# A change to a kernel

A Trainium2 kernel in raw Bass. Each change is traced through the code before it is run; then its result is given, and at the end why.

## The inputs

From the reference program:

~~~python
D_MODEL = 1024
BATCH = 1
SEQ = 1024
DEPTH = 2
GRID_W = 64
RET_HEADS = 4
RET_DK = 128
RET_DV = 128
RET_CHUNK = 128
NA_HEADS = 8
NA_DH = 64
NA_KH = 8
NA_KW = 16
GQA_HEADS = 8
GQA_KV_HEADS = 2
GQA_DH = 64
Q_BLOCK = 128
ROPE_THETA = 10000.0
RMS_EPS = 1e-6
LN_EPS = 1e-5
RET_W = RET_HEADS * RET_DV
NA_W = NA_HEADS * NA_DH
GQA_W = GQA_HEADS * GQA_DH
GQA_KV_W = GQA_KV_HEADS * GQA_DH
IN_SEGMENTS = (
    ("ret_q", RET_HEADS * RET_DK, False),
    ("ret_k", RET_HEADS * RET_DK, False),
    ("ret_v", RET_W, True),
    ("ret_z", RET_W, False),
    ("na_q", NA_W, False),
    ("na_k", NA_W, False),
    ("na_v", NA_W, True),
    ("na_z", NA_W, False),
    ("gqa_q", GQA_W, False),
    ("gqa_k", GQA_KV_W, False),
    ("gqa_v", GQA_KV_W, True),
    ("gqa_z", GQA_W, False),
    ("gate_a", D_MODEL, False),
    ("gate_b", D_MODEL, False),
    ("gate_c", D_MODEL, False),
)
D_IN = sum(s for _, s, _ in IN_SEGMENTS)
def setup_inputs(seed: int = 0) -> dict:
    key = jax.random.key(seed)
    ks = jax.random.split(key, 16)
    beta = (8.0 * DEPTH) ** -0.25
    x = jax.random.normal(ks[0], (BATCH, SEQ, D_MODEL), jnp.float32)
    seg_keys = jax.random.split(ks[1], len(IN_SEGMENTS))
    parts = [_dense(sk, (DEPTH, D_MODEL, size), D_MODEL, beta if is_v else 1.0)
             for sk, (_, size, is_v) in zip(seg_keys, IN_SEGMENTS)]
    w_in = jnp.concatenate(parts, axis=-1)
    eps = 2.0 ** (-5.0 - jnp.arange(RET_HEADS, dtype=jnp.float32))
    theta0 = jnp.log((1.0 - eps) / eps)
    ret_theta_fwd = theta0[None] + 0.1 * jax.random.normal(ks[2], (DEPTH, RET_HEADS), jnp.float32)
    ret_theta_bwd = theta0[None] + 0.1 * jax.random.normal(ks[3], (DEPTH, RET_HEADS), jnp.float32)
    ret_gn_gain = 1.0 + 0.02 * jax.random.normal(ks[4], (DEPTH, RET_W), jnp.float32)
    na_rpb = 0.02 * jax.random.normal(ks[5], (DEPTH, NA_HEADS, 2 * NA_KH - 1, 2 * NA_KW - 1), jnp.float32)
    gqa_q_norm = 1.0 + 0.02 * jax.random.normal(ks[6], (DEPTH, GQA_DH), jnp.float32)
    gqa_k_norm = 1.0 + 0.02 * jax.random.normal(ks[7], (DEPTH, GQA_DH), jnp.float32)
    w_branch_a = _dense(ks[8], (DEPTH, RET_W, D_MODEL), RET_W, beta)
    w_branch_b = _dense(ks[9], (DEPTH, NA_W, D_MODEL), NA_W, beta)
    w_branch_c = _dense(ks[10], (DEPTH, GQA_W, D_MODEL), GQA_W, beta)
    w_out = _dense(ks[11], (DEPTH, D_MODEL, D_MODEL), D_MODEL, beta)
    ln_gain = 1.0 + 0.02 * jax.random.normal(ks[12], (DEPTH, D_MODEL), jnp.float32)
    ln_bias = 0.02 * jax.random.normal(ks[13], (DEPTH, D_MODEL), jnp.float32)
    return {"x": x, "w_in": w_in, "ret_theta_fwd": ret_theta_fwd, "ret_theta_bwd": ret_theta_bwd,
            "ret_gn_gain": ret_gn_gain, "na_rpb": na_rpb, "gqa_q_norm": gqa_q_norm,
            "gqa_k_norm": gqa_k_norm, "w_branch_a": w_branch_a, "w_branch_b": w_branch_b,
            "w_branch_c": w_branch_c, "w_out": w_out, "ln_gain": ln_gain, "ln_bias": ln_bias}
def setup_inputs(seed=0):
    import zlib
    import numpy as np
    out = dict(_drawn_inputs(seed))
    spreads = {}
    factors = {'ret_theta_fwd': 22.408,
     'ret_gn_gain': 21.75,
     'na_rpb': 36.422,
     'gqa_q_norm': 8.0,
     'gqa_k_norm': 8.0,
     'w_branch_b': 8.0,
     'w_branch_c': 8.0}
    for name, (base, spread) in spreads.items():
        noise = np.random.default_rng([zlib.crc32(name.encode()), seed]).standard_normal(out[name].shape)
        drawn = base * np.exp(spread * noise) if base else spread * noise
        out[name] = __import__('jax').numpy.asarray(drawn.astype(out[name].dtype))
    for name, factor in factors.items():
        out[name] = (out[name] * factor).astype(out[name].dtype)
    return out
~~~

## The kernel

This version passes the check below. Parts that the changes do not touch are left out, as marked.

~~~python
import math
from contextlib import ExitStack
import concourse.bass as bass
from concourse import mybir
F32 = mybir.dt.float32
F32R = mybir.dt.float32r
BF16 = mybir.dt.bfloat16
ALU = mybir.AluOpType
ACT = mybir.ActivationFunctionType
AX = mybir.AxisListType
P = 128
BANK = 512
D_MODEL, SEQ, DEPTH = 1024, 1024, 2
NT = SEQ // P
NF = D_MODEL // P
GRID_W, NA_KH, NA_KW, NA_HEADS, DH = 64, 8, 16, 8, 64
RET_HEADS, DK, CHUNK = 4, 128, 128
KV_HEADS = 2
BR = 512
NB = BR // P
RPB_H, RPB_W = 2 * NA_KH - 1, 2 * NA_KW - 1
PAD_W = 2 * GRID_W - 1
REL_ROWS = 14
NEG = -1.0e30
ALPHA = (2.0 * DEPTH) ** 0.25
LN_EPS, RMS_EPS = 1e-5, 1e-6
RING = 4
COL, _at = {}, 0
for _name, _size in (("rq", 512), ("rk", 512), ("rv", 512), ("rz", 512), ("nq", 512), ("nk", 512), ("nv", 512),
                     ("nz", 512), ("cq", 512), ("ckv", 256), ("cz", 512), ("ga", 1024), ("gb", 1024), ("gc", 1024)):
    COL[_name] = _at
    _at += _size
BLOCKS = []
def _block(name, weight, col, ncol, kt, reader):
    BLOCKS.append((name, weight, col, ncol, kt, reader))
def _branch_end(m, z, gate, wb):
    _block(z, "w_in", COL[z], 512, NF, "act")
    for f in range(2):
        _block(f"{gate}{f}", "w_in", COL[gate] + f * BANK, BANK, NF, "act")
        _block(f"{wb}{f}", wb, f * BANK, BANK, NB, "dve")
for _n in ("nq", "nk", "nv"):
    _block(_n, "w_in", COL[_n], 512, NF, "act")
_branch_end(0, "nz", "gb", "w_b")
for _n in ("rq", "rk", "rv"):
    _block(_n, "w_in", COL[_n], 512, NF, "act")
_branch_end(1, "rz", "ga", "w_a")
_block("cq", "w_in", COL["cq"], 512, NF, "act")
_block("ckv", "w_in", COL["ckv"], 256, NF, "act")
_branch_end(2, "cz", "gc", "w_c")
for _f in range(2):
    _block(f"out{_f}", "w_out", _f * BANK, BANK, NF, "dve")
INDEX = {b[0]: i for i, b in enumerate(BLOCKS)}
CHUNKS = [(i, k) for i, b in enumerate(BLOCKS) for k in range(b[4])]
FIRST_CHUNK = [sum(b[4] for b in BLOCKS[:i]) for i in range(len(BLOCKS) + 1)]
def reads_before(block, reader):
    return 8 * sum(b[5] == reader for b in BLOCKS[:block])
BRANCH = (("nz", "gb", "w_b"), ("rz", "ga", "w_a"), ("cz", "gc", "w_c"))
TURN_X, TURN_O, TURN_Y = 0, (8, 16, 24), 32
TURNS = 40
def na_keys(qt):
    i = qt
    first = min(max(2 * i - NA_KH // 2, 0), SEQ // GRID_W - NA_KH)
    rows = NA_KH + (1 if 2 <= i <= NT - 3 else 0)
    return first * GRID_W, rows * GRID_W, first - 2 * i + NA_KH - 1 - 1
class Steps:
    def __init__(self, eng, sem):
        self.eng, self.sem, self.n = eng, sem, 0
    def done(self, ins):
        self.n += 1
        ins.then_inc(self.sem, 1)
    def wait(self):
        self.eng.wait_ge(self.sem, self.n)
def hybrid_encoder(nc, x, w_in, theta_f, theta_b, gn_gain, rpb, q_norm, k_norm, w_a, w_b, w_c, w_out,
                   ln_g, ln_b, c_ident, c_rope, c_axial, c_pos, c_edge, c_band, out):
    xcur = nc.dram_tensor("xcur", (SEQ, D_MODEL), F32, kind="Internal").ap()
    ysum = nc.dram_tensor("ysum", (SEQ, D_MODEL), F32, kind="Internal").ap()
    skew = nc.dram_tensor("skew", (DEPTH, NA_HEADS * RPB_H, GRID_W * PAD_W), F32, kind="Internal").ap()
# ... lines 78 to 83 left out
    with ExitStack() as ctx:
        def sb(name, shape, dt=F32):
            return ctx.enter_context(nc.sbuf_tensor(name, shape, dt))
        def sem(name):
            return ctx.enter_context(nc.semaphore(name))
# ... lines 89 to 94 left out
        work = sb("work", [P, 3 * NB * SEQ + 9472])
        ident = sb("ident", [P, P])
# ... lines 97 to 99 left out
        ps = ctx.enter_context(nc.psum_tensor("ps", [P, 8 * BANK], F32))
        def bank(u, n=1):
            return ps[:, u * BANK:(u + n) * BANK]
        LEN = NB * SEQ
        buf_a = work[:, 0:LEN].rearrange("p (c s) -> p c s", c=NB)
        buf_b = work[:, LEN:2 * LEN].rearrange("p (c s) -> p c s", c=NB)
        buf_c = work[:, 2 * LEN:3 * LEN].rearrange("p (c s) -> p c s", c=NB)
        REST = 3 * LEN
        def rest(a, n):
            return work[:, REST + a:REST + a + n]
        def rowtile(buf, t):
            return buf[:, :, t * P:(t + 1) * P]
        def heads64(buf, t):
            return rowtile(buf, t).rearrange("p c (g d) -> p c g d", d=DH)
        used = [0]
        def take(n):
            used[0] += n
            return small[:, used[0] - n:used[0]]
# ... lines 118 to 129 left out
        rstd = take(80)
        sumsq = take(80)
# ... lines 132 to 147 left out
        read_act = sem("read_act")
# ... lines 149 to 152 left out
        gated = sem("gated")
# ... lines 154 to 158 left out
        attn = []
# ... lines 160 to 182 left out
        ss_made = sem("ss_made")
        rms_made = sem("rms_made")
        kst_made = sem("kst_made")
        kt_full = sem("kt_full")
        kt_read = sem("kt_read")
# ... lines 188 to 195 left out
        dve_step = sem("dve_step")
# ... lines 197 to 222 left out
        g_p = [rest(0, 1024), rest(1024, 1024)]
        g_pt = [rest(2048, 1024), rest(3072, 1024)]
        q_stage = [rest(4096 + 1024 * s, 1024).rearrange("p (h w d) -> p h w d", h=8, w=2) for s in range(2)]
        k_stage = rest(6144, BANK)
        g_tmp = [rest(6656, 640), rest(7296, 640)]
        axial = rest(7936, 512).rearrange("p (t w d) -> p t w d", t=NT, w=2)
        qk_gain = rest(8448, 128)
        ckv = work[:, LEN:LEN + NT * 256].rearrange("p (t n) -> p t n", t=NT)
        k_stack = oT[:, 0]
# ... lines 232 to 235 left out
        def _(pe):
            def product(b):
                name, _, _, ncol, kt, _ = BLOCKS[b]
                by_channel = name in ("nq", "nk")
                for k in range(kt):
                    n = FIRST_CHUNK[b] + k
                    pe.wait_ge(w_ready, n + 1)
                    s = n % RING
                    for u in range(8):
                        if k == 0:
                            bank_free(b, u)
                        if by_channel:
                            c, half = u // 2, u % 2
                            tok = slice(half * BANK, (half + 1) * BANK)
                            cols = slice(c * P, (c + 1) * P)
                            dst = bank(u)
                            pe.matmul(dst, w_hi[:, s, cols], xT_hi[:, k, tok], start=k == 0, stop=False)
                            pe.matmul(dst, w_hi[:, s, cols], xT_lo[:, k, tok], start=False, stop=False)
                            mm = pe.matmul(dst, w_lo[:, s, cols], xT_hi[:, k, tok], start=False, stop=k == kt - 1)
                        else:
                            tok = slice(u * P, (u + 1) * P)
                            if name[:2] == "w_":
                                hi, lo = oT[:, 0, k, tok], oT[:, 1, k, tok]
                            else:
                                hi, lo = xT_hi[:, k, tok], xT_lo[:, k, tok]
                            dst = bank(u)[:, 0:ncol]
                            pe.matmul(dst, hi, w_hi[:, s, 0:ncol], start=k == 0, stop=False)
                            pe.matmul(dst, hi, w_lo[:, s, 0:ncol], start=False, stop=False)
                            mm = pe.matmul(dst, lo, w_hi[:, s, 0:ncol], start=False, stop=k == kt - 1)
                        if k == kt - 1:
                            mm.then_inc(bank_full, 1)
                    if k < kt - 1:
                        mm.then_inc(w_used, 1)
            def banks_read(b):
                if reads_before(b, "act"):
                    pe.wait_ge(read_act, reads_before(b, "act"))
                if reads_before(b, "dve"):
                    pe.wait_ge(read_dve, reads_before(b, "dve"))
            def bank_free(b, u):
                name = BLOCKS[b][0]
                if name in ("nz", "cz", "rz", "nq", "out0"):
                    return
                prev = BLOCKS[b - 1]
                which = read_act if prev[5] == "act" else read_dve
                pe.wait_ge(which, reads_before(b - 1, prev[5]) + u + 1)
            def turn(first, width, source_ready, source):
                for t in range(NT):
                    source_ready(t)
                    if t >= 4:
                        pe.wait_ge(turn_lo, first + t - 3)
                    dst = bank(2 * (t % 4), 2)
                    for f in range(width):
                        mm = pe.transpose(dst[:, f * P:(f + 1) * P], source(t, f), ident[:])
                    mm.then_inc(turn_full, 1)
            def branch_end(m):
                z, gate, wb = BRANCH[m]
                product(INDEX[z])
                banks_read(INDEX[z] + 1)
                turn(TURN_O[m], NB, lambda t: pe.wait_ge(gated, 8 * m + t + 1), lambda t, f: buf_a[:, f, t * P:(t + 1) * P])
                for f in range(2):
                    if f == 0:
                        pe.wait_ge(turn_lo, TURN_O[m] + NT)
                    product(INDEX[f"{gate}{f}"])
                    product(INDEX[f"{wb}{f}"])
            def attention(a, scores, n_keys, v_tile, before_pv):
                sig = attn[a]
                events = [0]
                turned_at = {}
                def s_step(i):
                    scores(i)
                def t_step(i):
                    pe.wait_ge(sig["p_ready"], i + 1)
                    if events[0]:
                        pe.wait_ge(sig["pt_act"], events[0])
                        pe.wait_ge(sig["pt_dve"], events[0])
                    probs = (na_p, g_p)[a][i % 2]
                    n = n_keys(i)
                    for j in range((n + P - 1) // P):
                        w = min(P, n - j * P)
                        mm = pe.transpose(bank(4, 2)[0:w, j * P:(j + 1) * P], probs[:, j * P:j * P + w], ident[:])
                    mm.then_inc(sig["pt_full"], 1)
                    events[0] += 1
                    turned_at[i] = events[0]
                def q_step(qt):
                    pe.wait_ge(sig["q_staged"], qt + 1)
                    if events[0]:
                        pe.wait_ge(sig["pt_act"], events[0])
                        pe.wait_ge(sig["pt_dve"], events[0])
                    for h in range(8):
                        mm = pe.transpose(bank(4, 2)[:, h * P:(h + 1) * P],
                                          q_stage[qt % 2][:, h].rearrange("p w d -> p (w d)"), ident[:])
                    mm.then_inc(sig["pt_full"], 1)
                    events[0] += 1
                    q_turned[qt] = events[0]
                def v_step(i):
                    qt, h = i // 8, i % 8
                    pe.wait_ge(sig["pt_act"], turned_at[i])
                    pe.wait_ge(sig["pt_dve"], turned_at[i])
                    if h == 0 and qt >= 2:
                        pe.wait_ge(sig["o_norm"], qt - 1)
                    turned = (na_pt, g_pt)[a][i % 2]
                    n = n_keys(i)
                    steps = (n + P - 1) // P
                    for j in range(steps):
                        w = min(P, n - j * P)
                        probs = na_pt_tail[0:w] if w < P else turned[:, j * P:(j + 1) * P]
                        mm = pe.matmul(bank(6 + qt % 2)[:, h * DH:(h + 1) * DH], probs, v_tile(i, j)[0:w],
                                       start=j == 0, stop=j == steps - 1)
                    mm.then_inc(sig["pv_done"], 1)
                if a == 1:
                    q_step(0)
                s_step(0)
                s_step(1)
                for i in range(64):
                    t_step(i)
                    if a == 1 and i % 8 == 4 and i // 8 + 1 < NT:
                        q_step(i // 8 + 1)
                    if i + 2 < 64:
                        s_step(i + 2)
                    if i >= 1:
                        v_step(i - 1)
                v_step(63)
# ... lines 358 to 388 left out
            def retention():
                for c in range(NT):
                    pe.wait_ge(v_weighted, c + 1)
                    if c == 0:
                        pe.wait_ge(qk_roped, 2 * NT)
                    if c >= 2:
                        pe.wait_ge(kvf_read, c - 1)
                        pe.wait_ge(kvb_read, c - 1)
                    dst = bank(2 * (c % 2), 2).rearrange("p (h w e) -> p h w e", h=RET_HEADS, w=2)
                    for h in range(RET_HEADS):
                        mm = pe.matmul(dst[:, h], buf_b[:, h, c * P:(c + 1) * P], v_w[c % 2][:, :, h], start=True, stop=True)
                    mm.then_inc(kv_full, 1)
                for c in range(NT):
                    if c == 0:
                        pe.wait_ge(kvf_read, NT)
                        pe.wait_ge(kvb_read, NT)
                    else:
                        pe.wait_ge(rt_read, 2 * c)
                    for h in range(RET_HEADS):
                        pe.transpose(bank(0)[:, h * P:(h + 1) * P], buf_b[:, h, c * P:(c + 1) * P], ident[:])
                    for h in range(RET_HEADS):
                        mm = pe.transpose(bank(1)[:, h * P:(h + 1) * P], buf_a[:, h, c * P:(c + 1) * P], ident[:])
                    mm.then_inc(rt_full, 1)
                    pe.wait_ge(rt_read, 2 * c + 2)
                    if c >= 1:
                        pe.wait_ge(rs_ready, c)
                    for h in range(RET_HEADS):
                        mm = pe.matmul(bank(2)[:, h * P:(h + 1) * P], kT_c[:, h], qT_c[:, h], start=True, stop=True)
                    mm.then_inc(rs_full, 1)
                    if c == 0:
                        pe.wait_ge(states_made, 1)
                    else:
                        pe.wait_ge(rx_read, c)
                    dst = bank(4, 2).rearrange("p (h w e) -> p h w e", h=RET_HEADS, w=2)
                    for h in range(RET_HEADS):
                        if c == 0:
                            pe.matmul(dst[:, h, 1], qT_c[:, h], st_all[:, 7, h], start=True, stop=True)
                        elif c == NT - 1:
                            pe.matmul(dst[:, h, 0], qT_c[:, h], st_all[:, c - 1, h], start=True, stop=True)
                        else:
                            pe.matmul(dst[:, h], qT_c[:, h], st_all[:, c - 1:c + 8:8, h], start=True, stop=True)
                    pe.wait_ge(rs_ready, c + 1)
                    if c >= 1:
                        pe.wait_ge(ro_copied, c)
                    for h in range(RET_HEADS):
                        mm = pe.matmul(bank(6)[:, h * P:(h + 1) * P], sT_c[:, h * P:(h + 1) * P],
                                       buf_c[:, h, c * P:(c + 1) * P], start=True, stop=True)
                    mm.then_inc(ro_full, 1)
            pe.wait_ge(prep_landed, 16)
            pe.wait_ge(consts_made, 4)
            with pe.Fori(0, DEPTH) as layer:
                turn(TURN_X, NF, lambda t: pe.wait_ge(x_landed[t], 16), lambda t, f: rest_x[:, t, f * P:(f + 1) * P])
                pe.wait_ge(turn_lo, NT)
                for name in ("nq", "nk", "nv"):
                    product(INDEX[name])
                banks_read(INDEX["nv"] + 1)
                attention(0, na_scores, lambda i: na_keys(i // 8)[1],
                          lambda i, j: buf_c[:, (i % 8) // 2, (na_keys(i // 8)[0] // P + j) * P + (i % 2) * DH:
                                             (na_keys(i // 8)[0] // P + j) * P + (i % 2) * DH + DH], None)
                pe.wait_ge(attn[0]["o_norm"], NT)
                branch_end(0)
                for name in ("rq", "rk", "rv"):
                    product(INDEX[name])
                banks_read(INDEX["rv"] + 1)
                retention()
                pe.wait_ge(rx_read, NT)
                branch_end(1)
                for name in ("cq", "ckv"):
                    product(INDEX[name])
                banks_read(INDEX["ckv"] + 1)
                for t in range(NT):
                    pe.wait_ge(kst_made, t + 1)
                    if t >= 1:
                        pe.wait_ge(kt_read, t)
                    for g in range(4):
                        mm = pe.transpose(bank(0)[:, g * P:(g + 1) * P], k_stage[:, g * P:(g + 1) * P], ident[:])
                    mm.then_inc(kt_full, 1)
                pe.wait_ge(kt_read, NT)
                attention(1, gqa_scores, lambda i: SEQ,
                          lambda i, j: ckv[:, j, P + ((i % 8) // 4) * DH:P + ((i % 8) // 4) * DH + DH], None)
                pe.wait_ge(attn[1]["o_norm"], NT)
                branch_end(2)
                banks_read(INDEX["out0"])
                turn(TURN_Y, NF, lambda t: pe.wait_ge(y_part, 40 + t + 1), lambda t, f: rest_x[:, t, f * P:(f + 1) * P])
                pe.wait_ge(turn_lo, TURNS)
                for f in range(2):
# ... lines 475 to 478 left out
        def _(act):
            step = Steps(act, act_step)
            def read_block(name, dst, func=ACT.Copy, scale=1.0):
                b = INDEX[name]
                ncol = BLOCKS[b][3]
                for u in range(8):
                    act.wait_ge(bank_full, 8 * b + u + 1)
                    act.activation(dst(u), bank(u)[:, 0:ncol], func, scale=scale).then_inc(read_act, 1)
            def rows(buf):
                return lambda u: rowtile(buf, u)
            def turn_reads(first, width, dst):
                for t in range(NT):
                    act.wait_ge(turn_full, first + t + 1)
                    for half in range(width // 4):
                        ins = act.activation(dst[:, 4 * half:4 * half + 4, t * P:(t + 1) * P],
                                             bank(2 * (t % 4) + half).rearrange("p (f s) -> p f s", f=4), ACT.Copy)
                    ins.then_inc(turn_hi, 1)
            def branch_end(m):
                z, gate, wb = BRANCH[m]
                read_block(z, rows(buf_b), ACT.Silu)
                turn_reads(TURN_O[m], NB, oT[:, 0])
                for f in range(2):
                    b = INDEX[f"{gate}{f}"]
                    for u in range(8):
                        act.wait_ge(bank_full, 8 * b + u + 1)
                        if f == 1:
                            act.wait_ge(y_part, 16 * m + u + 1)
                        act.activation(rowtile(buf_c, u), bank(u), ACT.Sigmoid).then_inc(read_act, 1)
            def attention(a, n_keys):
                sig = attn[a]
                events = [0]
                def exps(i):
                    act.wait_ge(sig["neg_max"], i + 1)
                    if a == 0:
                        src = na_p[i % 2][:, 0:n_keys(i)]
                    else:
                        src = bank(2 * (i % 2), 2)
                        if i >= 2:
                            act.wait_ge(sig["pt_full"], turned_at[i - 2])
                    act.activation((na_p, g_p)[a][i % 2][:, 0:n_keys(i)], src, ACT.Exp, bias=neg_max[:, i % 2:i % 2 + 1],
                                   accum_out=row_sum[:, i:i + 1]).then_inc(sig["p_ready"], 1)
                def q_read(qt):
                    events[0] += 1
                    act.wait_ge(sig["pt_full"], events[0])
                    act.activation(q_stack[qt % 2][:, 0:4], bank(4).rearrange("p (h q) -> p h q", h=4),
                                   ACT.Copy).then_inc(sig["pt_act"], 1)
                turned_at = {}
                if a == 1:
                    q_read(0)
                exps(0)
                exps(1)
                for i in range(64):
                    events[0] += 1
                    turned_at[i] = events[0]
                    act.wait_ge(sig["pt_full"], events[0])
                    if i >= 2:
                        act.wait_ge(sig["pv_done"], i - 1)
                    act.activation((na_pt, g_pt)[a][i % 2][:, 0:BANK], bank(4), ACT.Copy).then_inc(sig["pt_act"], 1)
                    if a == 1 and i % 8 == 4 and i // 8 + 1 < NT:
                        q_read(i // 8 + 1)
                    if i + 2 < 64:
                        exps(i + 2)
# ... lines 541 to 548 left out
            with act.Fori(0, DEPTH) as layer:
# ... lines 550 to 584 left out
                act.wait_ge(y_part, 32)
                read_block("cq", rows(buf_a))
                read_block("ckv", lambda u: ckv[:, u])
                for t in range(NT):
                    act.wait_ge(kt_full, t + 1)
                    act.activation(k_stack[:, :, t * P:(t + 1) * P], bank(0).rearrange("p (g s) -> p g s", g=4),
                                   ACT.Copy).then_inc(kt_read, 1)
                attention(1, lambda i: SEQ)
                branch_end(2)
# ... lines 594 to 597 left out
        def _(dve):
            step = Steps(dve, dve_step)
            def turn_reads(first, width, dst, hi):
                for t in range(NT):
                    dve.wait_ge(turn_hi, first + t + 1)
                    for half in range(width // 4):
                        cols = (slice(None), slice(4 * half, 4 * half + 4), slice(t * P, (t + 1) * P))
                        ins = dve.tensor_tensor(dst[cols], bank(2 * (t % 4) + half).rearrange("p (f s) -> p f s", f=4),
                                                hi[cols].bitcast(F32), ALU.subtract)
                    ins.then_inc(turn_lo, 1)
            def branch_end(m):
                z, gate, wb = BRANCH[m]
                zb = reads_before(INDEX[z], "act")
                for t in range(NT):
                    dve.wait_ge(read_act, zb + t + 1)
                    dve.tensor_tensor(rowtile(buf_a, t), rowtile(buf_a, t), rowtile(buf_b, t), ALU.mult).then_inc(gated, 1)
                turn_reads(TURN_O[m], NB, oT[:, 1], oT[:, 0])
                for f in range(2):
                    b = INDEX[f"{wb}{f}"]
                    gates = reads_before(INDEX[f"{gate}{f}"], "act")
                    for u in range(8):
                        dve.wait_ge(bank_full, 8 * b + u + 1)
                        dve.wait_ge(read_act, gates + u + 1)
                        y = rest_x[:, u, f * BANK:(f + 1) * BANK]
                        y4 = y.rearrange("p (c s) -> p c s", c=4)
                        g = dve.tensor_tensor(y4, bank(u).rearrange("p (c s) -> p c s", c=4), rowtile(buf_c, u), ALU.mult)
                        g.then_inc(read_dve, 1)
                        if m == 0:
                            dve.wait_ge(read_dve, reads_before(b, "dve") + u + 1)
                            dve.sem_inc(y_part, 1)
                        else:
                            dve.wait_ge(read_dve, reads_before(b, "dve") + u + 1)
                            dve.wait_ge(yprev_landed, 16 * (2 * (m - 1) + f + 1))
                            dve.tensor_tensor(y, y, yprev[:, u], ALU.add).then_inc(y_part, 1)
            yprev = work[:, LEN:2 * LEN].rearrange("p (t n) -> p t n", t=NT)
            def attention(a, row_max, n_keys, before):
                sig = attn[a]
                events = [0]
                def q_read(qt):
                    events[0] += 1
                    dve.wait_ge(sig["pt_full"], events[0])
                    dve.tensor_copy(q_stack[qt % 2][:, 4:8], bank(5).rearrange("p (h q) -> p h q", h=4))\
                       .then_inc(sig["pt_dve"], 1)
                def normalise(qt):
                    dve.wait_ge(sig["pv_done"], 8 * qt + 8)
                    step.done(dve.reciprocal(inv_sum, row_sum[:, 8 * qt:8 * qt + 8]))
                    step.wait()
                    dve.tensor_tensor(heads64(buf_a, qt), bank(6 + qt % 2).rearrange("p (c g d) -> p c g d", c=4, g=2),
                                      inv_sum.rearrange("p (c g) -> p c g", g=2).unsqueeze(3).to_broadcast([P, 4, 2, DH]),
                                      ALU.mult).then_inc(sig["o_norm"], 1)
                turned_at = {}
                if a == 1:
                    before(0)
                    q_read(0)
                    before(1)
                row_max(0, turned_at)
                row_max(1, turned_at)
                for i in range(64):
                    events[0] += 1
                    turned_at[i] = events[0]
                    dve.wait_ge(sig["pt_full"], events[0])
                    if a == 1:
                        if i >= 2:
                            dve.wait_ge(sig["pv_done"], i - 1)
                        dve.tensor_copy(g_pt[i % 2][:, BANK:2 * BANK], bank(5)).then_inc(sig["pt_dve"], 1)
                    elif n_keys(i) > BANK:
                        dve.wait_ge(sig["pv_done"], i)
                        dve.tensor_copy(na_pt_tail[0:64], bank(5)[0:64, 0:P]).then_inc(sig["pt_dve"], 1)
                    else:
                        dve.sem_inc(sig["pt_dve"], 1)
                    if a == 1 and i % 8 == 4 and i // 8 + 1 < NT:
                        q_read(i // 8 + 1)
                        if i // 8 + 2 < NT:
                            before(i // 8 + 2)
                    if i + 2 < 64:
                        row_max(i + 2, turned_at)
                    if i >= 1 and (i - 1) % 8 == 7:
                        normalise((i - 1) // 8)
                normalise(NT - 1)
            def na_max(i, turned_at):
                sig, (qt, h) = attn[0], (i // 8, i % 8)
                _, n, first = na_keys(qt)
                dve.wait_ge(sig["s_full"], i + 1)
                if i >= 2:
                    dve.wait_ge(sig["pt_full"], turned_at[i - 2])
                bias = bias_tab[:, h, first:first + n // GRID_W].rearrange("p j c -> p (j c)")
                step.done(dve.tensor_tensor_reduce(na_p[i % 2][:, 0:n], bank(2 * (i % 2), 2)[:, 0:n], bias, 1.0, -3.0e38,
                                                   ALU.add, ALU.max, neg_max_raw[:, i % 2:i % 2 + 1]))
                step.wait()
                dve.tensor_scalar(neg_max[:, i % 2:i % 2 + 1], neg_max_raw[:, i % 2:i % 2 + 1], -1.0, None, ALU.mult)\
                   .then_inc(sig["neg_max"], 1)
# ... lines 689 to 723 left out
            def retention():
# ... lines 725 to 787 left out
                var = moments.rearrange("p (k w) -> p k w", w=2)[:, :, 1]
                dve.tensor_scalar(rstd[:, 0:32], var, LN_EPS, None, ALU.add).then_inc(gn_var, 1)
                dve.wait_ge(gn_rstd, 1)
                dve.wait_ge(gain_landed, 16)
# ... lines 792 to 815 left out
                    step.done(ins)
                step.wait()
                dve.sem_inc(kvf_read, 1)
            def rms_rope(x4, n_heads, t, r, gain, post):
                m1 = g_tmp[0][:, 0:n_heads * DH].rearrange("p (h d) -> p h d", d=DH)
                m2 = g_tmp[1][:, 0:n_heads * DH].rearrange("p (h d) -> p h d", d=DH)
                c = n_heads // 2
                m1_4 = m1.rearrange("p (c g) d -> p c g d", g=2)
                step.done(dve.tensor_tensor(m1_4, x4, r.rearrange("p (c g) -> p c g", g=2).unsqueeze(3)
                                            .to_broadcast([P, c, 2, DH]), ALU.mult))
                step.wait()
                step.done(dve.tensor_tensor(m1, m1, gain.unsqueeze(1).to_broadcast([P, n_heads, DH]), ALU.mult))
                step.wait()
                sin = axial[:, t, 1].unsqueeze(1).to_broadcast([P, n_heads, 32])
                dve.tensor_tensor(m2[:, :, 0:32], m1[:, :, 32:64], sin, ALU.mult)
                step.done(dve.tensor_tensor(m2[:, :, 32:64], m1[:, :, 0:32], sin, ALU.mult))
                step.wait()
                m1w = m1.rearrange("p h (w d) -> p (h w) d", w=2)
                step.done(dve.tensor_tensor(m1w, m1w, axial[:, t, 0].unsqueeze(1).to_broadcast([P, 2 * n_heads, 32]),
                                            ALU.mult))
                step.wait()
                m2_4 = m2.rearrange("p (c g) d -> p c g d", g=2)
                dve.tensor_tensor(x4[:, :, :, 0:32], m1_4[:, :, :, 0:32], m2_4[:, :, :, 0:32], ALU.subtract)
                step.done(dve.tensor_tensor(x4[:, :, :, 32:64], m1_4[:, :, :, 32:64], m2_4[:, :, :, 32:64], ALU.add))
                step.wait()
            def k4(t):
                return ckv[:, t, 0:P].rearrange("p (c g d) -> p c g d", c=1, g=2)
            def gqa_prepare():
                dve.wait_ge(gqa_consts, 16 * 3)
                base = reads_before(INDEX["cq"], "act")
                for t in range(NT):
                    dve.wait_ge(read_act, base + t + 1)
                    sq = g_tmp[0][:, 0:512].rearrange("p (c g d) -> p c g d", c=4, g=2)
                    step.done(dve.tensor_tensor(sq, heads64(buf_a, t), heads64(buf_a, t), ALU.mult))
                    step.wait()
                    step.done(dve.tensor_reduce(sumsq[:, 8 * t:8 * t + 8], g_tmp[0][:, 0:512].rearrange("p (h d) -> p h d", d=DH),
                                                AX.X, ALU.add))
                    step.wait()
                base += 8
                for t in range(NT):
                    dve.wait_ge(read_act, base + t + 1)
                    sq = g_tmp[0][:, 0:128]
                    step.done(dve.tensor_tensor(sq, ckv[:, t, 0:P], ckv[:, t, 0:P], ALU.mult))
                    step.wait()
                    step.done(dve.tensor_reduce(sumsq[:, 64 + 2 * t:66 + 2 * t], sq.rearrange("p (h d) -> p h d", d=DH),
                                                AX.X, ALU.add))
                    step.wait()
                dve.tensor_scalar(sumsq[:, 0:80], sumsq[:, 0:80], 1.0 / DH, RMS_EPS, ALU.mult, ALU.add).then_inc(ss_made, 1)
                dve.wait_ge(rms_made, 1)
                for t in range(NT):
                    rms_rope(k4(t), 2, t, rstd[:, 64 + 2 * t:66 + 2 * t], qk_gain[:, DH:2 * DH], None)
                    if t >= 1:
                        dve.wait_ge(kt_full, t)
                    st = k_stage.rearrange("p (g w b d) -> p g w b d", g=2, w=2, b=2)
                    kk = ckv[:, t, 0:P].rearrange("p (g d) -> p g d", g=2)
                    for b in range(2):
                        ins = dve.tensor_copy(st[:, :, 0, b].bitcast(F32R), kk)
                    step.done(ins)
                    step.wait()
                    for b in range(2):
                        ins = dve.tensor_tensor(st[:, :, 1, b], kk, st[:, :, 0, b], ALU.subtract)
                    ins.then_inc(kst_made, 1)
                for t in range(NT):
                    rms_rope(heads64(buf_a, t), 8, t, rstd[:, 8 * t:8 * t + 8], qk_gain[:, 0:DH], None)
            def stage_q(qt):
                st = q_stage[qt % 2].rearrange("p (c g) w d -> p c g w d", g=2)
                q = heads64(buf_a, qt)
                for g in range(2):
                    ins = dve.tensor_scalar(st[:, :, g, 0].bitcast(F32R), q[:, :, g], DH ** -0.5, None, ALU.mult)
                step.done(ins)
                step.wait()
                for g in range(2):
                    ins = dve.scalar_tensor_tensor(out=st[:, :, g, 1], in0=q[:, :, g], scalar=DH ** -0.5, in1=st[:, :, g, 0],
                                                   op0=ALU.mult, op1=ALU.subtract)
                ins.then_inc(attn[1]["q_staged"], 1)
            def out_project():
                b = INDEX["out0"]
# ... lines 893 to 950 left out
        def _(pool):
            pad = work[0:NA_HEADS * RPB_H, 0:2 * PAD_W].rearrange("p (l w) -> p l w", l=2)
            pool.memset(pad, NEG).then_inc(pad_made, 1)
            pool.memset(half_neg, -0.5).then_inc(consts_made, 1)
            pool.memset(row_neg[:], NEG).then_inc(consts_made, 1)
            pool.memset(row_pick[:], 0.0).then_inc(pad_made, 1)
            pool.wait_ge(pad_made, 2)
            pool.memset(row_pick[:, 0, 0:64], 1.0).then_inc(consts_made, 1)
            pool.memset(row_pick[:, 1, 64:P], 1.0).then_inc(consts_made, 1)
            pool.wait_ge(consts_made, 4)
            step = Steps(pool, pool_step)
            def split(first, last):
                for n in range(first, last):
                    s, ncol = n % RING, BLOCKS[CHUNKS[n][0]][3]
                    pool.wait_ge(w_landed[s], 16 * (n // RING + 1))
                    if n >= RING:
                        wait_used(n - RING)
                    step.done(pool.tensor_scalar(w_hi[:, s, 0:ncol], w_raw[:, s, 0:ncol], 1.0, 1.0, ALU.mult, ALU.mult))
                    step.wait()
                    pool.tensor_tensor(w_lo[:, s, 0:ncol], w_raw[:, s, 0:ncol], w_hi[:, s, 0:ncol].bitcast(F32), ALU.subtract)\
                        .then_inc(w_ready, 1)
            def wait_used(n):
                b, k = CHUNKS[n]
                if k == BLOCKS[b][4] - 1:
                    pool.wait_ge(bank_full, 8 * b + 8)
                else:
                    pool.wait_ge(w_used, n - b + 1)
            def power(dst, src):
                return pool.tensor_tensor(dst, src, half_neg.to_broadcast(list(src.shape)), ALU.pow)
            with pool.Fori(0, DEPTH) as layer:
                step.n = 0
                split(0, FIRST_CHUNK[INDEX["rz"]] + 4)
                pool.wait_ge(gn_var, 1)
                power(rstd[:, 0:32], rstd[:, 0:32]).then_inc(gn_rstd, 1)
                split(FIRST_CHUNK[INDEX["rz"]] + 4, FIRST_CHUNK[INDEX["cz"]])
                pool.wait_ge(ss_made, 1)
                power(rstd[:, 0:80], sumsq[:, 0:80]).then_inc(rms_made, 1)
                split(FIRST_CHUNK[INDEX["cz"]], len(CHUNKS))
                for t in range(NT):
                    pool.wait_ge(ln_var, t + 1)
                    power(rstd[:, t:t + 1], rstd[:, t:t + 1]).then_inc(ln_rstd, 1)
                    if t >= 1:
                        pool.wait_ge(ln_scaled, t)
                        pool.tensor_tensor(x_res[:, t - 1], x_res[:, t - 1], ln_rows[:, 1], ALU.add).then_inc(ln_done, 1)
                pool.wait_ge(ln_scaled, NT)
                pool.tensor_tensor(x_res[:, NT - 1], x_res[:, NT - 1], ln_rows[:, 1], ALU.add).then_inc(ln_done, 1)
                pool.sem_inc(layer_end, 1)
                pool.wait_ge(layer_go, layer + 1)
        @block.sync
        def _(sp):
            sp.dma_start(xcur, x[0]).then_inc(xcur_copied, 16)
            sp.dma_start(ident[:], c_ident).then_inc(prep_landed, 16)
            pad = work[0:NA_HEADS * RPB_H, 0:2 * PAD_W].rearrange("p (l w) -> p l w", l=2)
            sp.wait_ge(pad_made, 1)
# ... lines 1005 to 1025 left out
                def at(name):
                    return FIRST_CHUNK[INDEX[name]]
# ... lines 1028 to 1049 left out
                def spill(m, f):
                    sp.wait_ge(y_part, 16 * m + 8 * f + 8)
                    sp.dma_start(ysum_tiles[:, :, f * BANK:(f + 1) * BANK], rest_x[:, :, f * BANK:(f + 1) * BANK])\
                      .then_inc(y_spilled, 16)
# ... lines 1054 to 1098 left out
_INS = ["x", "w_in", "ret_theta_fwd", "ret_theta_bwd", "ret_gn_gain", "na_rpb", "gqa_q_norm", "gqa_k_norm",
# ... lines 1100 to 1110 left out
    def tiles(a):
        both = np.stack([np.cos(a), np.sin(a)], 1).astype(f)
        return np.ascontiguousarray(both.reshape(NT, P, -1).transpose(1, 0, 2).reshape(P, -1))
# ... lines 1114 to 1124 left out
def kernel(**inputs):
# ... lines 1126 to 1132 left out
    for name, a in given.items():
        arrays[f"in_{name}"] = a
        args.append(nc.dram_tensor(f"in_{name}", a.shape, mybir.dt.from_np(a.dtype), kind="ExternalInput").ap())
    args.append(nc.dram_tensor("out_0", (1, SEQ, D_MODEL), F32, kind="ExternalOutput").ap())
# ... lines 1137 to 1140 left out
~~~

## The check

Each version is built for the chip and then run in the instruction-level simulator with its race detector on. The run must end, and the outputs must be finite and agree with the reference within bounds. A version can fail by a data race, a semaphore race, a deadlock, NaN or inf, wrong values, a read of memory that it has not written, or a refusal by the build. The simulator fills memory that was never written with NaN and refuses most reads of bytes that still belong to an earlier tile.

## Change 1, to the kernel above

~~~diff
--- before.py
+++ after.py
@@ -33,20 +33,19 @@
 BLOCKS = []
 def _block(name, weight, col, ncol, kt, reader):
     BLOCKS.append((name, weight, col, ncol, kt, reader))
-def _branch_end(m, z, gate, wb):
-    _block(z, "w_in", COL[z], 512, NF, "act")
+def _project(*names):
+    for n in names:
+        _block(n, "w_in", COL[n], 256 if n == "ckv" else 512, NF, "act")
+def _merge(gate, wb):
     for f in range(2):
         _block(f"{gate}{f}", "w_in", COL[gate] + f * BANK, BANK, NF, "act")
         _block(f"{wb}{f}", wb, f * BANK, BANK, NB, "dve")
-for _n in ("nq", "nk", "nv"):
-    _block(_n, "w_in", COL[_n], 512, NF, "act")
-_branch_end(0, "nz", "gb", "w_b")
-for _n in ("rq", "rk", "rv"):
-    _block(_n, "w_in", COL[_n], 512, NF, "act")
-_branch_end(1, "rz", "ga", "w_a")
-_block("cq", "w_in", COL["cq"], 512, NF, "act")
-_block("ckv", "w_in", COL["ckv"], 256, NF, "act")
-_branch_end(2, "cz", "gc", "w_c")
+_project("nq", "nk", "nv", "nz")
+_merge("gb", "w_b")
+_project("rq", "rk", "rv", "rz")
+_merge("ga", "w_a")
+_project("cq", "ckv", "cz")
+_merge("gc", "w_c")
 for _f in range(2):
     _block(f"out{_f}", "w_out", _f * BANK, BANK, NF, "dve")
 INDEX = {b[0]: i for i, b in enumerate(BLOCKS)}
@@ -223,7 +222,7 @@
         g_p = [rest(0, 1024), rest(1024, 1024)]
         g_pt = [rest(2048, 1024), rest(3072, 1024)]
         q_stage = [rest(4096 + 1024 * s, 1024).rearrange("p (h w d) -> p h w d", h=8, w=2) for s in range(2)]
-        k_stage = rest(6144, BANK)
+        k_stage = rest(0, NT * BANK).rearrange("p (t s) -> p t s", t=NT)
         g_tmp = [rest(6656, 640), rest(7296, 640)]
         axial = rest(7936, 512).rearrange("p (t w d) -> p t w d", t=NT, w=2)
         qk_gain = rest(8448, 128)
@@ -273,7 +272,7 @@
                     pe.wait_ge(read_dve, reads_before(b, "dve"))
             def bank_free(b, u):
                 name = BLOCKS[b][0]
-                if name in ("nz", "cz", "rz", "nq", "out0"):
+                if name in ("nq", "nz", "rz", "gc0", "out0"):
                     return
                 prev = BLOCKS[b - 1]
                 which = read_act if prev[5] == "act" else read_dve
@@ -289,8 +288,9 @@
                     mm.then_inc(turn_full, 1)
             def branch_end(m):
                 z, gate, wb = BRANCH[m]
-                product(INDEX[z])
-                banks_read(INDEX[z] + 1)
+                if m < 2:
+                    product(INDEX[z])
+                    banks_read(INDEX[z] + 1)
                 turn(TURN_O[m], NB, lambda t: pe.wait_ge(gated, 8 * m + t + 1), lambda t, f: buf_a[:, f, t * P:(t + 1) * P])
                 for f in range(2):
                     if f == 0:
@@ -453,15 +453,13 @@
                 retention()
                 pe.wait_ge(rx_read, NT)
                 branch_end(1)
-                for name in ("cq", "ckv"):
+                for name in ("cq", "ckv", "cz"):
                     product(INDEX[name])
-                banks_read(INDEX["ckv"] + 1)
+                banks_read(INDEX["cz"] + 1)
                 for t in range(NT):
                     pe.wait_ge(kst_made, t + 1)
-                    if t >= 1:
-                        pe.wait_ge(kt_read, t)
                     for g in range(4):
-                        mm = pe.transpose(bank(0)[:, g * P:(g + 1) * P], k_stage[:, g * P:(g + 1) * P], ident[:])
+                        mm = pe.transpose(bank(t)[:, g * P:(g + 1) * P], k_stage[:, t, g * P:(g + 1) * P], ident[:])
                     mm.then_inc(kt_full, 1)
                 pe.wait_ge(kt_read, NT)
                 attention(1, gqa_scores, lambda i: SEQ,
@@ -495,7 +493,8 @@
                     ins.then_inc(turn_hi, 1)
             def branch_end(m):
                 z, gate, wb = BRANCH[m]
-                read_block(z, rows(buf_b), ACT.Silu)
+                if m < 2:
+                    read_block(z, rows(buf_b), ACT.Silu)
                 turn_reads(TURN_O[m], NB, oT[:, 0])
                 for f in range(2):
                     b = INDEX[f"{gate}{f}"]
@@ -585,9 +584,10 @@
                 act.wait_ge(y_part, 32)
                 read_block("cq", rows(buf_a))
                 read_block("ckv", lambda u: ckv[:, u])
+                read_block("cz", rows(buf_c), ACT.Silu)
                 for t in range(NT):
                     act.wait_ge(kt_full, t + 1)
-                    act.activation(k_stack[:, :, t * P:(t + 1) * P], bank(0).rearrange("p (g s) -> p g s", g=4),
+                    act.activation(k_stack[:, :, t * P:(t + 1) * P], bank(t).rearrange("p (g s) -> p g s", g=4),
                                    ACT.Copy).then_inc(kt_read, 1)
                 attention(1, lambda i: SEQ)
                 branch_end(2)
@@ -610,7 +610,8 @@
                 zb = reads_before(INDEX[z], "act")
                 for t in range(NT):
                     dve.wait_ge(read_act, zb + t + 1)
-                    dve.tensor_tensor(rowtile(buf_a, t), rowtile(buf_a, t), rowtile(buf_b, t), ALU.mult).then_inc(gated, 1)
+                    dve.tensor_tensor(rowtile(buf_a, t), rowtile(buf_a, t), rowtile(buf_c if m == 2 else buf_b, t),
+                                      ALU.mult).then_inc(gated, 1)
                 turn_reads(TURN_O[m], NB, oT[:, 1], oT[:, 0])
                 for f in range(2):
                     b = INDEX[f"{wb}{f}"]
@@ -667,12 +668,17 @@
                         dve.sem_inc(sig["pt_dve"], 1)
                     if a == 1 and i % 8 == 4 and i // 8 + 1 < NT:
                         q_read(i // 8 + 1)
-                        if i // 8 + 2 < NT:
-                            before(i // 8 + 2)
                     if i + 2 < 64:
                         row_max(i + 2, turned_at)
                     if i >= 1 and (i - 1) % 8 == 7:
                         normalise((i - 1) // 8)
+                    if a == 1 and i >= 5:
+                        qt, part = (i + 3) // 8 + 1, (i + 3) % 8
+                        if qt < NT:
+                            if part < 5:
+                                q_parts(qt, part)
+                            elif part == 5:
+                                stage_q(qt)
                 normalise(NT - 1)
             def na_max(i, turned_at):
                 sig, (qt, h) = attn[0], (i // 8, i % 8)
@@ -816,28 +822,32 @@
                     step.done(ins)
                 step.wait()
                 dve.sem_inc(kvf_read, 1)
-            def rms_rope(x4, n_heads, t, r, gain, post):
+            def rms_rope(x4, n_heads, t, r, gain, part):
                 m1 = g_tmp[0][:, 0:n_heads * DH].rearrange("p (h d) -> p h d", d=DH)
                 m2 = g_tmp[1][:, 0:n_heads * DH].rearrange("p (h d) -> p h d", d=DH)
                 c = n_heads // 2
                 m1_4 = m1.rearrange("p (c g) d -> p c g d", g=2)
-                step.done(dve.tensor_tensor(m1_4, x4, r.rearrange("p (c g) -> p c g", g=2).unsqueeze(3)
-                                            .to_broadcast([P, c, 2, DH]), ALU.mult))
-                step.wait()
-                step.done(dve.tensor_tensor(m1, m1, gain.unsqueeze(1).to_broadcast([P, n_heads, DH]), ALU.mult))
-                step.wait()
+                m2_4 = m2.rearrange("p (c g) d -> p c g d", g=2)
+                m1w = m1.rearrange("p h (w d) -> p (h w) d", w=2)
                 sin = axial[:, t, 1].unsqueeze(1).to_broadcast([P, n_heads, 32])
-                dve.tensor_tensor(m2[:, :, 0:32], m1[:, :, 32:64], sin, ALU.mult)
-                step.done(dve.tensor_tensor(m2[:, :, 32:64], m1[:, :, 0:32], sin, ALU.mult))
-                step.wait()
-                m1w = m1.rearrange("p h (w d) -> p (h w) d", w=2)
-                step.done(dve.tensor_tensor(m1w, m1w, axial[:, t, 0].unsqueeze(1).to_broadcast([P, 2 * n_heads, 32]),
-                                            ALU.mult))
-                step.wait()
-                m2_4 = m2.rearrange("p (c g) d -> p c g d", g=2)
-                dve.tensor_tensor(x4[:, :, :, 0:32], m1_4[:, :, :, 0:32], m2_4[:, :, :, 0:32], ALU.subtract)
-                step.done(dve.tensor_tensor(x4[:, :, :, 32:64], m1_4[:, :, :, 32:64], m2_4[:, :, :, 32:64], ALU.add))
-                step.wait()
+                if part == 0:
+                    ins = dve.tensor_tensor(m1_4, x4, r.rearrange("p (c g) -> p c g", g=2).unsqueeze(3)
+                                            .to_broadcast([P, c, 2, DH]), ALU.mult)
+                elif part == 1:
+                    ins = dve.tensor_tensor(m1, m1, gain.unsqueeze(1).to_broadcast([P, n_heads, DH]), ALU.mult)
+                elif part == 2:
+                    dve.tensor_tensor(m2[:, :, 0:32], m1[:, :, 32:64], sin, ALU.mult)
+                    ins = dve.tensor_tensor(m2[:, :, 32:64], m1[:, :, 0:32], sin, ALU.mult)
+                elif part == 3:
+                    ins = dve.tensor_tensor(m1w, m1w, axial[:, t, 0].unsqueeze(1).to_broadcast([P, 2 * n_heads, 32]),
+                                            ALU.mult)
+                else:
+                    dve.tensor_tensor(x4[:, :, :, 0:32], m1_4[:, :, :, 0:32], m2_4[:, :, :, 0:32], ALU.subtract)
+                    ins = dve.tensor_tensor(x4[:, :, :, 32:64], m1_4[:, :, :, 32:64], m2_4[:, :, :, 32:64], ALU.add)
+                step.done(ins)
+                step.wait()
+            def q_parts(qt, part):
+                rms_rope(heads64(buf_a, qt), 8, qt, rstd[:, 8 * qt:8 * qt + 8], qk_gain[:, 0:DH], part)
             def k4(t):
                 return ckv[:, t, 0:P].rearrange("p (c g d) -> p c g d", c=1, g=2)
             def gqa_prepare():
@@ -851,6 +861,11 @@
                     step.done(dve.tensor_reduce(sumsq[:, 8 * t:8 * t + 8], g_tmp[0][:, 0:512].rearrange("p (h d) -> p h d", d=DH),
                                                 AX.X, ALU.add))
                     step.wait()
+                dve.tensor_scalar(sumsq[:, 0:64], sumsq[:, 0:64], 1.0 / DH, RMS_EPS, ALU.mult, ALU.add).then_inc(ss_made, 1)
+                dve.wait_ge(rms_made, 1)
+                for qt in range(2):
+                    for part in range(5):
+                        q_parts(qt, part)
                 base += 8
                 for t in range(NT):
                     dve.wait_ge(read_act, base + t + 1)
@@ -860,13 +875,12 @@
                     step.done(dve.tensor_reduce(sumsq[:, 64 + 2 * t:66 + 2 * t], sq.rearrange("p (h d) -> p h d", d=DH),
                                                 AX.X, ALU.add))
                     step.wait()
-                dve.tensor_scalar(sumsq[:, 0:80], sumsq[:, 0:80], 1.0 / DH, RMS_EPS, ALU.mult, ALU.add).then_inc(ss_made, 1)
-                dve.wait_ge(rms_made, 1)
+                dve.tensor_scalar(sumsq[:, 64:80], sumsq[:, 64:80], 1.0 / DH, RMS_EPS, ALU.mult, ALU.add).then_inc(ss_made, 1)
+                dve.wait_ge(rms_made, 2)
                 for t in range(NT):
-                    rms_rope(k4(t), 2, t, rstd[:, 64 + 2 * t:66 + 2 * t], qk_gain[:, DH:2 * DH], None)
-                    if t >= 1:
-                        dve.wait_ge(kt_full, t)
-                    st = k_stage.rearrange("p (g w b d) -> p g w b d", g=2, w=2, b=2)
+                    for part in range(5):
+                        rms_rope(k4(t), 2, t, rstd[:, 64 + 2 * t:66 + 2 * t], qk_gain[:, DH:2 * DH], part)
+                    st = k_stage[:, t].rearrange("p (g w b d) -> p g w b d", g=2, w=2, b=2)
                     kk = ckv[:, t, 0:P].rearrange("p (g d) -> p g d", g=2)
                     for b in range(2):
                         ins = dve.tensor_copy(st[:, :, 0, b].bitcast(F32R), kk)
@@ -875,8 +889,6 @@
                     for b in range(2):
                         ins = dve.tensor_tensor(st[:, :, 1, b], kk, st[:, :, 0, b], ALU.subtract)
                     ins.then_inc(kst_made, 1)
-                for t in range(NT):
-                    rms_rope(heads64(buf_a, t), 8, t, rstd[:, 8 * t:8 * t + 8], qk_gain[:, 0:DH], None)
             def stage_q(qt):
                 st = q_stage[qt % 2].rearrange("p (c g) w d -> p c g w d", g=2)
                 q = heads64(buf_a, qt)
@@ -982,10 +994,13 @@
                 split(0, FIRST_CHUNK[INDEX["rz"]] + 4)
                 pool.wait_ge(gn_var, 1)
                 power(rstd[:, 0:32], rstd[:, 0:32]).then_inc(gn_rstd, 1)
-                split(FIRST_CHUNK[INDEX["rz"]] + 4, FIRST_CHUNK[INDEX["cz"]])
+                split(FIRST_CHUNK[INDEX["rz"]] + 4, FIRST_CHUNK[INDEX["ckv"]] + 6)
                 pool.wait_ge(ss_made, 1)
-                power(rstd[:, 0:80], sumsq[:, 0:80]).then_inc(rms_made, 1)
-                split(FIRST_CHUNK[INDEX["cz"]], len(CHUNKS))
+                power(rstd[:, 0:64], sumsq[:, 0:64]).then_inc(rms_made, 1)
+                split(FIRST_CHUNK[INDEX["ckv"]] + 6, FIRST_CHUNK[INDEX["cz"]] + 4)
+                pool.wait_ge(ss_made, 2)
+                power(rstd[:, 64:80], sumsq[:, 64:80]).then_inc(rms_made, 1)
+                split(FIRST_CHUNK[INDEX["cz"]] + 4, len(CHUNKS))
                 for t in range(NT):
                     pool.wait_ge(ln_var, t + 1)
                     power(rstd[:, t:t + 1], rstd[:, t:t + 1]).then_inc(ln_rstd, 1)
~~~

### Trace

1. Hunks in diff order.
- `_project`/`_merge` rebuild `BLOCKS`: block order, `INDEX`, `CHUNKS`, `FIRST_CHUNK`.
- `k_stage` goes from `rest(6144, BANK)` to `rest(0, NT * BANK)`, viewed as [P, 8, 512].
- `bank_free`: the skip list loses `cz` and gains `gc0`.
- PE `branch_end`: no `product`/`banks_read` of z for m = 2.
- PE main: `cz` is projected beside `cq` and `ckv`; K transposes go to `bank(t)`; the `kt_read, t` wait is removed.
- ACT: `cz` Silu is read early into `buf_c`; K reads come from `bank(t)`.
- DVE `branch_end`: gating at m = 2 reads `buf_c`.
- DVE `attention`: Q rope and `stage_q` are spread over iterations; `before(i // 8 + 2)` is removed.
- `rms_rope` is cut into five parts; `q_parts` is new.
- `gqa_prepare`: `ss_made`/`rms_made` are used twice; the `kt_full` wait and the final Q loop are removed.
- Pool: `split` boundaries move, and `power` is done in two column ranges.

2. Block order. The old sequence was nq nk nv nz gb0 w_b0 gb1 w_b1 rq rk rv rz ga0 w_a0 ga1 w_a1 cq ckv cz gc0 w_c0 gc1 w_c1 out0 out1. The new calls emit the same one, with `256 if n == "ckv"`. All `reads_before` counts, weight columns and `w_used` numbers therefore stand. PE, ACT and Pool still visit the blocks in this order.

3. `k_stage` overlap. It covers rest 0..4095, which is `g_p` (0..2047) and `g_pt` (2048..4095). `q_stage` starts at 4096 and `g_tmp` at 6656, so neither is touched. Could ACT write `g_p[0]` while PE still reads `k_stage`? ACT has waited `kt_full` up to 8 in its own K loop before `attention(1, ...)`. DVE writes `g_pt` only after `pt_full`, and PE raises that after `pe.wait_ge(kt_read, NT)`. Both overlaps are ordered.

4. Older contents of rest 0..4095. `rest_x` holds branch outputs that the sync queue spills; its address is not printed. DVE enters through `dve.wait_ge(gqa_consts, 16 * 3)` and already wrote `g_tmp` behind that wait. The constants' DMA lines are left out. If `rest_x` starts at rest 0 with 8192 columns, `axial` (7936..8447) overlaps tile 7 in half f = 1, and `g_tmp` already overlaps both halves. The same spill gate then covers the new region. Where that gate sits is not visible.

5. K transposes. For t = 0, 3, 7 PE waits `kst_made` 1, 4, 8 and writes banks 0, 3, 7. Each bank is written once. ACT reads `bank(t)` after `kt_full` t + 1 while PE is in a later bank, so there is no collision. Are all banks free at t = 0? `banks_read(INDEX["cz"] + 1)` waits for every ACT read through `cz` and every earlier DVE read. The removed `kt_full` wait protected reuse of a single stage; tile t now has its own 512 columns. The removed `kt_read` wait protected bank 0 only. Neither is missed.

6. `bank_free`. `cz` now waits on `read_act` at ckv's base + u + 1, which matches its new predecessor on the banks. `gc0` returns without a wait; what used the banks last? For banks 0, 2, 4 and 6 it was `turn(TURN_O[2], ...)`, followed by `pe.wait_ge(turn_lo, TURN_O[m] + NT)` before the product at f == 0. DVE raises `turn_lo` after `turn_hi`, so both readers have finished. Before the turn, `o_norm` NT covers banks 6 and 7; `p_ready` covers the score banks; `pt_act`/`pt_dve` in `v_step(63)` cover 4 and 5.

7. `buf_c` for cz. ACT passes `act.wait_ge(y_part, 32)` before `cq`, so every branch 1 gate has been consumed by DVE. At the far end, could ACT's gc0 Sigmoid overwrite z before gating reads it? ACT first runs `turn_reads`, up to `turn_full` for t = 7. PE raised that after waiting `gated` 24, so all eight z tiles have been read. `q_stack`'s definition is left out, as is the storage touched by `gqa_max` and `gqa_scores`; no printed line puts them in `buf_c`.

8. Does `buf_b` stay safe? `ckv` still sits there; z no longer overwrites it. Any branch 2 `yprev` load has to follow attention. Its wait is not printed, but in the passing version z lived in `buf_b` until gating, and gating still follows all of `normalise` on DVE.

9. Pool against PE and DVE. Pool splits through ckv chunk 5, then waits `ss_made` 1. Of `cq`, `ckv` and `cz`, that increment needs only the eight `cq` reads: all `cq` chunks are split, PE finishes `cq`, ACT reads it, DVE sums it. Splitting ckv+5 waits on use of ckv+1, which PE reaches by way of `bank_free` on `cq` reads. After `power(rstd[:, 0:64])` Pool splits ckv 6, 7 and cz 0..3. For cz+3, `wait_used` needs `bank_full` of the whole ckv product, whose chunks are ready. Then `ss_made` 2 needs ckv reads only, not `cz`. No cycle appears here.

10. Sync queue. Weight loading is partly left out. With Pool paused at ckv+6, a four-slot ring can hold loads through cz+1, where it formerly reached cz+3 before the `ss_made` wait. A stall would need the constants queued behind cz+2 or later; no printed line shows that order, so it stays a residual risk.

11. `rstd`/`sumsq`. DVE writes columns 64..79 of `sumsq` after `rms_made` 1, when Pool has finished with 0..63. Pool's second power writes `rstd` 64..79 while DVE may read only Q columns. K rope waits `rms_made` 2. LN reuse waits for `ln_var`, long after. Each semaphore has one incrementing engine, and the first increment is awaited before the second is issued.

12. Spread Q work. i = 5..9 gives qt 2, parts 0..4; i = 10 gives `stage_q(2)`; i = 11, 12 give nothing. i = 29 starts qt 5 and i = 34 stages it. i = 45..49 rope qt 7 and i = 50 stages it; i = 53 gives qt 8, rejected. PE's `q_step(2)` is at i = 12 and needs `q_staged` 3, produced at DVE trip 10. Trip 10 needs `pv_done` 9 (`v_step(8)`, PE trip 9) and scores 12 (PE trip 10). PE reaches both before it blocks. Tiles 0 and 1 are roped in `gqa_prepare` and staged by `before(0)` and `before(1)`.

13. Hazards in that spread. `stage_q(2)` rewrites `q_stage[0]`; DVE passed `q_read(0)` on `pt_full`, raised by the transpose that read it. `buf_a` tile qt is staged at trip 8qt - 6 and overwritten by `normalise(qt)` at 8qt + 8 (or the tail call). `g_tmp` lives across trips; printed `normalise` and the copies do not use it. `gqa_max` is partly left out. Every part ends in `step.done(ins)` and `step.wait()`, so the part-to-part dependencies keep a completion wait, which the Trainium skill requires for a Vector read after a write.

14. Operands. Apart from `bank(t)`, new slices are SBUF views of unchanged dtype; the F32R bitcast of the K stage is retained. Pool touches only SBUF. Total `work` size is unchanged.

15. Weighing. No printed line gives a race, cycle or unwritten read. The riskiest new access is z held in `buf_c` across the attention, closed by `gated` 24 through `turn_full`; the widened `k_stage` over `g_p` is closed by `kt_full` and `kt_read`. Left-out storage and the sync queue's order keep some doubt. The forecast is a pass.

Verdict before the run: it passes the check (chance of passing: 84 in 100).

### Result

The version failed with a data race.

~~~text
RaceCondition: Single-core race (core 0)
READ(work) without proper synchronization with prior op WRITE(work) which is DVE instruction #1029, but this READ is only synchronized with DVE instructions through #1028.
Prior Instruction I-11402 : DVE TensorTensor wait:S[dve_step]>=295 out=[dt.float32@work_set+896:[[21760, 128], [1024, 4], [1, 128]]] in=[dt.float32@ps_set+3584:[[4096, 128], [1, 512]], dt.float32@small_set+66:[[400, 128], [1, 8], [0, 64]]] op=AluOpType.mult  update:S[gqa_o_norm]++1
Current Instruction I-11418 : DVE TensorTensor wait:S[read_act]>=120 out=[dt.float32@work_set+896:[[21760, 128], [1024, 4], [1, 128]]] in=[dt.float32@work_set+896:[[21760, 128], [1024, 4], [1, 128]], dt.float32@work_set+9088:[[21760, 128], [1024, 4], [1, 128]]] op=AluOpType.mult  update:S[gated]++1
~~~

## Trying a fix

Offset 896 in `work` is tile 7 of `buf_a`. DVE #1029 is the multiply of `normalise(7)`, which raises `gqa_o_norm`; the reader is the gating multiply of `branch_end(2)` for t = 7, waiting only for `read_act` 120. Fourteen ACT blocks precede `cz`, so 120 means 112 + 8 reads of z. Before the change PE started `cz` only after `o_norm` NT, so `read_act` 120 also proved the normalise complete. Adding `cz` to the PE loop beside `cq` and `ckv` made that count arrive before attention. A repair must let DVE wait for its last normalise. Tile 6 is covered by the last reciprocal's `step.wait()`. Branches 0 and 1 still project z after `o_norm` and `rx_read`. One wait at the end of DVE `attention` keeps the early projection.

~~~diff
--- before.py
+++ after.py
@@ -681,4 +681,5 @@
                                 stage_q(qt)
                 normalise(NT - 1)
+                dve.wait_ge(sig["o_norm"], NT)
             def na_max(i, turned_at):
                 sig, (qt, h) = attn[0], (i // 8, i % 8)
~~~

Each attention raises `o_norm` eight times, all on DVE before the new wait, so NT is reached without help from another engine and no cycle arises. It completes the tile 7 write before any gating read. PE already waits for the same count in each layer. What remains is a fault hidden behind this one, likely in the left-out sync queue loads around `buf_b` and `buf_c`, or in the second layer's semaphore resets. A pass is the likelier outcome. Chance of passing: 85 in 100.

The patched version passed the check.

The run confirms that a DVE wait for `o_norm` before gating removes the race and that the check finds no second fault behind it; the patched version was not run on a chip. The patch cures the fault for the check and keeps the early `cz`. Tile 7 alone needed the wait, yet it stands before all eight gating multiplies. After attention 0 it is redundant, since `nz` is projected after PE's own `o_norm` wait.

## Why change 1 failed

A Vector read after a write by the same engine, with no explicit drain between, needs a completion wait. The race message applies that rule, and the VectorE page of the Trainium skill agrees. Before the change PE's `pe.wait_ge(attn[1]["o_norm"], NT)` stood ahead of the `cz` product, so `bank_full`, ACT's read and `read_act` carried the completion back to DVE. That page also measured that one intervening DVE op removes the stale read. Here gating tiles 0 to 6 lie between.

On a chip. Only the checker objects to this; by the code and the pages no harm to the result on a chip follows (not run).

The trace in hindsight. Step 7 is right about `buf_c` but incomplete. It asked whether `buf_c` survives until gating and closed with "all eight z tiles have been read", but did not ask what orders the multiply's other operand, `rowtile(buf_a, t)`.

Step 6 credited `o_norm` NT with freeing banks 6 and 7 on PE, and missed that the same wait had also ordered DVE's gating through `cz`. Step 8's "gating still follows all of `normalise` on DVE" is true of issue order, but it does not show that the last multiply has completed. Step 13 stopped at the overwrite by `normalise(qt)` and applied the read-after-write rule only to the rope parts. Step 15's "No printed line gives a race, cycle or unwritten read" is therefore false.

The final multiply of the printed `normalise`, with no DVE wait on `o_norm` after it, beside `dve.wait_ge(read_act, zb + t + 1)` and the moved `cz` read, showed the fault. Steps 9 and 12 hold.

To carry over. When a product is moved ahead of a stage, list every ordering its old position carried transitively, including one engine's own earlier write. For each Vector read of such a write, name the completion wait or explicit drain rather than the issue order.
